# A change to a kernel

A Trainium2 kernel in Tile for eight cores. Each change is traced through the code before it is run; then its result is given, and at the end why.

## The inputs

From the reference program:

~~~python
D_MODEL = 1024
BATCH = 1
SEQ = 256
DEPTH = 1
ATT_HEADS = 8
HEAD_DIM = 64
ATT_WIDTH = ATT_HEADS * HEAD_DIM
CONV_GROUPS = 8
CONV_WIDTH = D_MODEL - ATT_WIDTH
CONV_K = 3
FFN_CONV_K = 3
D_FF = 2816
Q_BLOCK = 128
RMS_EPS = 1e-6
IN_COLS = 3 * ATT_WIDTH + 3 * CONV_WIDTH + 2 * D_MODEL
IN_SPLITS = (ATT_WIDTH, 2 * ATT_WIDTH, 3 * ATT_WIDTH,
             3 * ATT_WIDTH + CONV_WIDTH, 3 * ATT_WIDTH + 2 * CONV_WIDTH,
             3 * ATT_WIDTH + 3 * CONV_WIDTH, 3 * ATT_WIDTH + 3 * CONV_WIDTH + D_MODEL)
GDN_HEADS = 8
GDN_DK = 128
GDN_DV = 128
GDN_CONV = 4
GDN_CHUNK = 64
FOX_HEADS = 8
FOX_DH = 128
FOX_BLOCK = 128
D_FF_2 = 4 * D_MODEL
EPS = 1e-6
GDN_QK_W = GDN_HEADS * GDN_DK
GDN_V_W = GDN_HEADS * GDN_DV
FOX_W = FOX_HEADS * FOX_DH
IN_SPLITS_2 = (GDN_QK_W, GDN_QK_W, GDN_V_W, GDN_V_W, GDN_HEADS, GDN_HEADS,
             FOX_W, FOX_W, FOX_W, FOX_HEADS, D_MODEL, D_MODEL)
N_IN = sum(IN_SPLITS_2)
_drawn_inputs = setup_float32
def setup_float32(seed=0):
    out = dict(first_inputs(seed))
    for name, value in second_inputs(seed + 1).items():
        if name != "x":
            out[name + "_2"] = value
    return out
def setup_float32(seed=0):
    import zlib
    import numpy as np
    out = dict(_drawn_inputs(seed))
    spreads = {}
    factors = {'norm_mix_g_2': 7.848,
     'gdn_norm_g_2': 8.0,
     'fox_q_norm_g_2': 21.394,
     'fox_k_norm_g_2': 8.0,
     'norm_mlp_g_2': 16.811}
    for name, (base, spread) in spreads.items():
        noise = np.random.default_rng([zlib.crc32(name.encode()), seed]).standard_normal(out[name].shape)
        drawn = base * np.exp(spread * noise) if base else spread * noise
        out[name] = __import__('jax').numpy.asarray(drawn.astype(out[name].dtype))
    for name, factor in factors.items():
        out[name] = (out[name] * factor).astype(out[name].dtype)
    return out
def setup_inputs():
    return {k: jnp.asarray(v).astype(jnp.bfloat16) for k, v in setup_float32(0).items()}
~~~

## The kernel

This version passes the check below. Parts that the changes do not touch are left out, as marked.

~~~python
from concourse import mybir
import concourse.bass as bass
A = mybir.AluOpType
AF = mybir.ActivationFunctionType
AX = mybir.AxisListType
BF = mybir.dt.bfloat16
F32 = mybir.dt.float32
HF = mybir.dt.float16
ALL = ("core_a", "core_b", "hbm")
EPS = 1e-6
NEG = -1.0e30
def input_shard_spec():
    return {
        "conv_mix_w": (None, None, ALL),
        "w_att_branch": (None, None, ALL),
        "w_conv_branch": (None, None, ALL),
        "w_out": (None, ALL, None),
        "w_down": (None, ALL, None),
        "gdn_a_log_2": (None, ALL),
        "gdn_dt_bias_2": (None, ALL),
        "fox_f_bias_2": (None, ALL),
        "w_proj_gdn_2": (None, None, ALL),
# ... lines 23 to 27 left out
FF = (128, 128, 96)
FO = (0, 128, 256)
def kernel(tc, ins, outs):
    nc = tc.nc
    out = outs[0]
    V, S, G, T = nc.vector, nc.scalar, nc.gpsimd, nc.tensor
    with tc.sbuf_pool(name="w", bufs=1) as wp, tc.sbuf_pool(name="a", bufs=1) as ap, \
            tc.psum_pool(name="ps", bufs=4) as pp, tc.psum_pool(name="psb", bufs=4) as pq:
        tags = {}
        for grp in (("xt", "h2c_"), ("sqj", "part_r2", "part_r4", "part_r7", "part_r9"), ("xs", "fin"), ("hT", "ot"),
# ... lines 38 to 44 left out
        def sb(shape, dt, name):
            return ap.tile(shape, dt, name=name, tag=tags.get(name, name))
        def ps():
            return pp.tile([128, 512], F32, name="pst", tag="pst")
        def psb():
            return pq.tile([128, 512], F32, name="psu", tag="psu")
        def mm(o, l, r, start, stop):
            return T.matmul(o, lhsT=l, rhs=r, start=start, stop=stop, skip_group_check=True)
        def warm(n, after):
            t = psb()
            for i in range(n):
                d = mm(t[:], ones_d[:], ones_d[:].unsqueeze(1).broadcast_to([128, 4, 128]), True, True)
                if after is not None:
                    tc.add_manual_dep(d.ins, after.ins.name, NS, reason="fill")
        LE, GE, SI = "natural_log_exp_and_others", "gelu_apprx_tanh_and_others", "silu_and_others"
        NS = mybir.DependencyInfo(mybir.DependencyClass.NoSync, mybir.DependencyReason.DATA)
        phase = {"pre": None, "ops": []}
        def table(name, *after):
            ins = S.preload_act_table_set(name).ins
            if phase["pre"] is not None:
                tc.add_manual_dep(ins, phase["pre"].name, NS, reason="table order")
            for o in phase["ops"] + [i.ins for i in after]:
                tc.add_manual_dep(ins, o.name, NS, reason="table order")
            phase["pre"], phase["ops"] = ins, []
        def act(*a, **k):
            ins = S.activation(*a, **k).ins
            tc.add_manual_dep(ins, phase["pre"].name, NS, reason="table order")
            phase["ops"].append(ins)
        def w3(src, k=128):
            return src.rearrange("(a p) f -> p a f", p=k)
        xt = sb([128, 2, 1024], BF, "xt")
        nc.sync.dma_start(out=xt[:, 0, :], in_=ins["x"][0, 0:128, :])
        nc.scalar.dma_start(out=xt[:, 1, :], in_=ins["x"][0, 128:256, :])
        g0r = sb([8, 128], BF, "g0r")
# ... lines 79 to 81 left out
        nc.scalar.dma_start(out=cmr[:, 64:128], in_=ins["conv_mix_w"][0])
        table(LE)
        pid = nc.partition_id()
        wA = wp.tile([128, 8, 5, 128], BF, name="wA", tag="wA")
        win = w3(ins["w_in"][0])
        for t in (1, 0, 2):
            src = win[:, :, 0:3072].rearrange("p a (u t c) -> p a t u c", t=3, c=512)[:, :, t]
            for u in range(2):
                nc.sync.dma_start(out=wA[:, :, t, 64 * u:64 * u + 64], in_=src[:, :, u, bass.ds(pid * 64, 64)])
        cfr = sb([3, 2, 352], BF, "cfr")
        nc.sync.dma_start(out=cfr[:], in_=ins["conv_ffn_w"][0].rearrange("t (g f) -> t g f", g=2)[:, :, bass.ds(pid * 352, 352)])
        gcr = sb([4, 3, 128], BF, "gcr")
        nc.sync.dma_start(out=gcr[:], in_=ins["gdn_conv_w_2"][0].rearrange("t (s f) -> t s f", s=3)[:, :, bass.ds(pid * 128, 128)])
        for j in range(2):
            nc.sync.dma_start(out=wA[:, :, 3 + j, :], in_=win[:, :, bass.ds(pid * 128 + 3072 + 1024 * j, 128)])
        xl = sb([32, 1024], BF, "xl")
        nc.sync.dma_start(out=xl[:], in_=ins["x"][0, bass.ds(pid * 32, 32), :])
        wac = wp.tile([128, 8, 128], BF, name="wac")
        nc.sync.dma_start(out=wac[0:64], in_=w3(ins["w_att_branch"][0], 64))
        nc.sync.dma_start(out=wac[64:128], in_=w3(ins["w_conv_branch"][0], 64))
        wo = wp.tile([128, 1024], BF, name="wo")
        nc.sync.dma_start(out=wo[:], in_=ins["w_out"][0])
        wu = wp.tile([128, 8, 2, 352], BF, name="wu", tag="wB")
        wup = w3(ins["w_up"][0])
        for g in range(2):
            nc.sync.dma_start(out=wu[:, :, g, :], in_=wup[:, :, bass.ds(pid * 352 + 2816 * g, 352)])
        sm3 = sb([1, 3], BF, "sm3")
        for i, n in enumerate(("gdn_a_log_2", "gdn_dt_bias_2", "fox_f_bias_2")):
            nc.sync.dma_start(out=sm3[:, i:i + 1], in_=ins[n][:, :])
        SY = mybir.DependencyInfo(mybir.DependencyClass.Sync, mybir.DependencyReason.DATA)
        wd = wp.tile([128, 3, 1024], BF, name="wd")
        w2 = wp.tile([128, 8, 9, 128], BF, name="w2")
        w5 = wp.tile([128, 8, 3], BF, name="w5")
        wpa = wp.tile([128, 8, 128], BF, name="wpa")
        wpb = wp.tile([128, 8, 128], BF, name="wpb")
        wo2 = wp.tile([128, 1024], BF, name="wo2")
        late = {}
        win2 = w3(ins["w_in_2"][0])
        def load(opener, *names):
            for n in names:
                for d in late_loads(n):
                    tc.add_manual_dep(d.ins, opener.ins.name, SY, reason="load window")
        def late_loads(n):
            dma = nc.sync.dma_start
            if n == "wd":
                yield dma(out=wd[:, 0:2, :], in_=w3(ins["w_down"][0, 0:256, :]))
                yield dma(out=wd[0:96, 2, :], in_=ins["w_down"][0, 256:352, :])
            elif n == "w5":
                for i, o in enumerate((4096, 4104, 7184)):
                    yield dma(out=w5[:, :, i:i + 1], in_=win2[:, :, bass.ds(pid + o, 1)])
            elif n == "wpa":
                yield dma(out=wpa[:], in_=w3(ins["w_proj_gdn_2"][0]))
            elif n == "wpb":
                yield dma(out=wpb[:], in_=w3(ins["w_proj_fox_2"][0]))
            elif n == "wo2":
                yield dma(out=wo2[:], in_=ins["w_out_2"][0])
            elif n == "wu2":
                late[n] = wp.tile([128, 8, 512], BF, name="wu2", tag="wA")
                for h in range(2):
                    yield dma(out=late[n][:, 4 * h:4 * h + 4], in_=w3(ins["w_up_2"][0, 512 * h:512 * h + 512]))
            elif n == "wd2":
                late[n] = wp.tile([128, 4, 1024], BF, name="wd2", tag="wB")
                for h in range(2):
                    yield dma(out=late[n][:, 2 * h:2 * h + 2], in_=w3(ins["w_down_2"][0, 256 * h:256 * h + 256]))
            else:
                off = (0, 1024, 2048, 3072, 4112, 5136, 6160, 7192, 8216)[n]
                yield dma(out=w2[:, :, n, :], in_=win2[:, :, bass.ds(pid * 128 + off, 128)])
        def const(shape, dt, val, name):
            t = sb(shape, dt, name)
            V.memset(t[:], val)
            return t
        def tri(dt, keep, fill, pat, base, cm, name, op=A.is_ge):
            t = sb([128, 128], dt, name)
            G.memset(t[:], keep)
            G.affine_select(out=t[:], in_=t[:], pattern=[[pat, 128]], compare_op=op, fill=fill, base=base,
                            channel_multiplier=cm)
            return t
        ones_d = const([128, 128], BF, 1.0 / 1024, "ones_d")
        warm(14, None)
        ident = tri(BF, 0.0, 1.0, -1, 0, 1, "ident", A.not_equal)
        ones_h = const([128, 128], BF, 1.0 / 128, "ones_h")
        ones_1 = const([128, 128], BF, 1.0, "ones_1")
        neg1 = const([128, 128], BF, -1.0, "neg1")
        eps_t = const([128, 1], F32, EPS, "eps_t")
        one_t = const([128, 1], F32, 1.0, "one_t")
        m_st = tri(BF, 0.0, NEG, 1, -1, -1, "m_st")
        negl = tri(BF, -1.0, 0.0, -1, 0, 1, "negl")
        m_ps = tri(BF, 0.0, -NEG, -1, -1, 1, "m_ps")
        m_in = tri(BF, 0.0, NEG, 1, 0, -1, "m_in")
        m_fx = tri(BF, 0.0, NEG, -1, 0, 1, "m_fx")
        triu = tri(BF, 1.0, 0.0, 1, 0, -1, "triu")
# ... lines 173 to 178 left out
        for i, n in enumerate(("gdn_norm_g_2", "fox_q_norm_g_2", "fox_k_norm_g_2")):
            G.dma_start(out=grows[48 + i:49 + i, :], in_=ins[n][:, :])
        lm = sb([128, 7, 128], BF, "lm")
        G.memset(lm[:], -1.0)
        for l in range(7):
            bsz = 1 << l
            nb = 64 // bsz
            G.memset(lm[:, l, :].rearrange("p (b h w) -> p b h w", h=2, w=bsz)[:, :, 1, :], 0.0)
            v = lm[:, l, :].rearrange("p (b h w) -> p b h w", h=2, w=bsz)[:, :, 0, :]
            G.affine_select(out=v, in_=v, pattern=[[-2 * bsz, nb], [0, bsz]], compare_op=A.is_ge, fill=0.0, base=-bsz,
                            channel_multiplier=1)
# ... lines 190 to 195 left out
        rst = sb([128, 2], F32, "rst")
        act(rst[:], st[:], AF.Ln, bias=eps_t[:], scale=1.0 / 1024)
        act(rst[:], rst[:], AF.Exp, scale=-0.5)
        xs = sb([128, 2, 1024], HF, "xs")
        for b in range(2):
# ... lines 201 to 220 left out
        def proj(o, w, n=8):
            for k in range(n):
                mm(o, wA[:, k, w, :], hT[:, k, :], k == 0, k == n - 1)
# ... lines 224 to 226 left out
        with tc.collective(replica_groups=[list(range(8))], shared_outs=[recv[n][:] for n in recv],
                           sems=len(recv)) as cc:
            sems = dict(zip(recv, cc.sems))
            def bcast(n, src):
                inc = cc.remote_dma_broadcast_einops(recv[n][:], src[:], remote_sem=sems[n], repeat="R p f -> S p R f")
                cc.wait_inc(sems[n], inc, acquire=[recv[n][:]])
            def a2a(n, src):
                inc = cc.remote_dma_broadcast_einops(recv[n][:], src[:], remote_sem=sems[n],
                                                     rearrange="R p S f -> S p R f")
                cc.wait_inc(sems[n], inc, acquire=[recv[n][:]])
# ... lines 237 to 292 left out
            x0 = sb([128, 256], F32, "x0")
# ... lines 294 to 317 left out
            def merge(th, ya, yc, name, dt):
                t = sb([128, 512], F32, name + "_t")
                V.scalar_tensor_tensor(t[:, 256:512], th[:, 256:512], 1.0, yc, A.add, A.mult)
                V.scalar_tensor_tensor(t[:, 0:256], th[:, 0:256], 1.0, ya, A.add, A.mult)
                m = sb([128, 256], dt, name)
                V.tensor_tensor(m[:], t[:, 0:256], t[:, 256:512], A.add)
                return m
            def rows_out(n, act_, w, nk, scale, kr=None):
                part = sb([128, 8, 8, 32], recv[n].dtype, "part_" + n)
                cut = (0, 2, 4, 6, 7, 8)
                tl = [(psb if i % 2 else ps)() for i in range(5)]
                for k in range(nk):
                    kk = 128 if kr is None else kr[k]
                    for i in range(5):
                        for j in range(cut[i], cut[i + 1]):
                            o = 256 * (j - cut[i])
                            last = mm(tl[i][:, o:o + 256], w(k)[0:kk, 128 * j:128 * j + 128], act_(k)[0:kk],
                                      k == 0 and o == 0, k == nk - 1)
                for i in range(5):
                    j0, j1 = cut[i], cut[i + 1]
                    o = part[:, :, j0:j1, :].rearrange("p s j c -> p j s c")
                    src = tl[i][:, 0:256 * (j1 - j0)].rearrange("p (j s c) -> p j s c", s=8, c=32)
                    if i % 2 == 0:
                        S.activation(o, src, AF.Copy, scale=scale)
                    else:
                        V.tensor_scalar(o, src, scale, None, A.mult)
                a2a(n, part[:].rearrange("p s j c -> p s (j c)"))
                warm(10, last)
            def gb(c):
                return gT[:, c:c + 8].unsqueeze(2).broadcast_to([128, 8, 32])
            def v3(t):
                return t.rearrange("p (j c) -> p j c", c=32)
            def sumsq(src, name, fill):
                sq = sb([128, 256], BF, "sq_" + name)
                S.activation(sq[:], src, AF.Square)
                m = ps()
                for j in range(8):
                    last = mm(m[:, 0:32], ones_d[:], sq[:, 32 * j:32 * j + 32], j == 0, j == 7)
                warm(fill, last)
                r = sb([128, 32], F32, "rs_" + name)
                act(r[:], m[:, 0:32], AF.Ln, bias=eps_t[:])
                act(r[:], r[:], AF.Exp, scale=-0.5)
                return r[:].unsqueeze(1).broadcast_to([128, 8, 32])
            def rs_sum(n, *names):
                p = ps()
                for r in range(8):
                    first = mm(p[:, 0:256], ident[:], recv[n][:, r, :], r == 0, r == 7)
                    if r == 0:
                        load(first, *names)
                return p[:, 0:256]
            def residual(n, res, gpost, name, *names):
                p = rs_sum(n, *names)
                x1 = sb([128, 256], F32, "x_" + name)
                if gpost is None:
                    V.tensor_tensor(x1[:], p, res[:], A.add)
                    return x1
                og = sb([128, 256], F32, "og_" + name)
                r = sumsq(p, "a" + name, 7)
                V.tensor_tensor(v3(og[:]), v3(p), gb(gpost), A.mult)
                V.tensor_tensor(v3(og[:]), v3(og[:]), r, A.mult)
                V.tensor_tensor(x1[:], og[:], res[:], A.add)
                return x1
            def prenorm(x1, gpre, name):
                xg = sb([128, 256], F32, "xg_" + name)
                r = sumsq(x1[:], "b" + name, 13)
                V.tensor_tensor(v3(xg[:]), v3(x1[:]), gb(gpre), A.mult)
                h = sb([128, 256], HF, "h_" + name)
                V.tensor_tensor(v3(h[:]), v3(xg[:]), r, A.mult)
                return h
            def hall(n):
                t = recv[n][:].rearrange("p r (j c) -> p r j c", c=32)
                return lambda k: t[:, :, k, :]
            ypa, ypc = ps(), ps()
            for r in range(8):
                first = mm(ypa[:, 0:256], wac[0:64, r, :], recv["r1"][0:64, r, :], r == 0, r == 7)
                if r == 0:
                    load(first, "wd", 1)
                mm(ypc[:, 0:256], wac[64:128, r, :], recv["r1"][64:128, r, :], r == 0, r == 7)
            mg1 = merge(th1, ypa[:, 0:256], ypc[:, 0:256], "mg1", HF)
            rows_out("r2", lambda k: mg1[:], lambda k: wo[:], 1, 0.5)
            table(LE)
            x1 = residual("r2", x0, 8, "1", 0, 2, "w5")
            h1 = prenorm(x1, 16, "1")
            bcast("r3", h1)
            table(GE)
            h1a = hall("r3")
            f1 = sb([128, 3, 256], HF, "f1")
            us = sb([128, 6, 258], HF, "us")
# ... lines 406 to 409 left out
            for m in range(3):
                cps = []
                for g in (1, 0):
                    M = FF[m]
                    p = ps()
                    for k in range(8):
                        first = mm(p[0:M, 0:256], wu[:, k, g, FO[m]:FO[m] + M], h1a(k), k == 0, k == 7)
                        if m == 0 and g == 1 and k == 0:
                            load(first, 4, 5, 6, 3, 7, "wpa", "wpb")
                    i = g * 3 + m
                    if m < 2:
                        S.copy(us[:, i, 2:258], p[:, 0:256])
                        q, t0 = 2 * m + g, 12 + 3 * i
                        V.tensor_scalar(cvt[:, q, :], us[:, i, 0:256], gTc[:, t0:t0 + 1], None, A.mult)
                        V.scalar_tensor_tensor(cvt[:, q, :], us[:, i, 1:257], gTc[:, t0 + 1:t0 + 2], cvt[:, q, :],
                                               A.mult, A.add)
                        V.scalar_tensor_tensor(cva[:, q, :], us[:, i, 2:258], gTc[:, t0 + 2:t0 + 3], cvt[:, q, :],
                                               A.mult, A.add)
                        cps.append(cva[:, q, :])
                        continue
                    S.copy(us[0:M, i, 2:258], p[0:M, 0:256])
                    c = psb()
                    for t in range(3):
                        mm(c[0:M, 0:256], dg[0:M, 3 * g + t, 0:M], us[0:M, i, t:t + 256], t == 0, t == 2)
                    cps.append(c[0:M, 0:256])
                act(gl[0:M, m, :], cps[0], AF.Gelu_apprx_tanh)
                V.tensor_tensor(f1[0:M, m, :], cps[1], gl[0:M, m, :], A.mult)
            rows_out("r4", lambda k: f1[:, k, :], lambda k: wd[:, k, :], 3, 1.0, FF)
            table(LE)
            cbp = ps()
            mm(cbp[:, 0:3], ones_1[0:1, :], sm3[:], True, True)
            coef = sb([128, 2, 3], F32, "coef")
            biasr = sb([128, 2, 3], F32, "biasr")
            sgn = sb([128, 2, 3], F32, "sgn")
            V.memset(coef[:], 1.0)
            V.memset(coef[:, :, 1:2], -1.0)
            V.memset(biasr[:], 0.0)
            V.memset(sgn[:], -1.0)
            V.memset(sgn[:, :, 0:1], 1.0)
            ea = sb([128, 1], F32, "ea")
            act(ea[:], cbp[:, 0:1], AF.Exp)
            for b in range(2):
                V.tensor_scalar(coef[:, b, 0:1], ea[:], -1.0, None, A.mult)
                V.tensor_copy(biasr[:, b, 0:1], cbp[:, 1:2])
                V.tensor_scalar(biasr[:, b, 2:3], cbp[:, 2:3], -1.0, None, A.mult)
            x2 = residual("r4", x1, 24, "2", 8, "wo2")
            h2 = prenorm(x2, 32, "2")
            bcast("r5", h2)
            h2t = recv["r5"][:].rearrange("p r (j c) -> p r j c", c=32)
            def h2k(k):
                return h2t[:, :, k, :]
            def proj2(o, i):
                ins = [mm(o, w2[:, k, i, :], h2k(k), k == 0, k == 7) for k in range(8)]
                return ins[0]
            cv = sb([128, 3, 260], HF, "cv")
            V.memset(cv[:, :, 0:3], 0.0)
            sil = sb([128, 3, 256], HF, "sil")
            kp_ = ps()
            first = proj2(kp_[:, 0:256], 1)
            load(first, "wu2", "wd2")
            V.tensor_copy(cv[:, 1, 3:259], kp_[:, 0:256])
            sp_ = ps()
            for k in range(8):
                mm(sp_[0:3, 0:256], w5[:, k, :], h2k(k), k == 0, k == 7)
            g3f = sb([3, 256], F32, "g3f")
            S.copy(g3f[:], sp_[0:3, 0:256])
            def conv(i, c):
                for t in range(4):
                    mm(c, dg2[:, 4 * i + t, :], cv[:, i, t:t + 256], t == 0, t == 3)
            def silu(o, c, n, name):
                t = sb([128, n], F32, "sg_" + name)
                S.activation(t[:], c, AF.Abs)
                act(t[:], t[:], AF.Exp, scale=-1.0)
                act(t[:], t[:], AF.Ln, bias=one_t[:])
                V.scalar_tensor_tensor(t[:], c, 0.0, t[:], A.min, A.subtract)
                act(t[:], t[:], AF.Exp)
                V.tensor_tensor(o, c, t[:], A.mult)
            c = ps()
            conv(1, c[:, 0:256])
            silu(sil[:, 1, :], c[:, 0:256], 256, "k")
            sp_ = ps()
            for b in range(2):
                mm(sp_[:, 3 * b:3 * b + 3], g3f[:, 128 * b:128 * b + 128], ident_f[0:3, 0:3], True, True)
            u3 = sb([128, 6], F32, "u3")
            sgn2, bias2, coef2 = (t[:].rearrange("p a b -> p (a b)") for t in (sgn, biasr, coef))
            V.tensor_tensor(u3[:], sp_[:, 0:6], sgn2, A.mult)
            V.tensor_tensor(u3[:], u3[:], bias2, A.add)
            u3a = sb([128, 6], F32, "u3a")
            S.activation(u3a[:], u3[:], AF.Abs)
            act(u3a[:], u3a[:], AF.Exp, scale=-1.0)
            act(u3a[:], u3a[:], AF.Ln, bias=one_t[:])
            g3 = sb([128, 6], F32, "g3")
            V.scalar_tensor_tensor(g3[:], u3[:], 0.0, u3a[:], A.max, A.add)
            V.tensor_tensor(g3[:], g3[:], coef2, A.mult)
            gh = sb([128, 2, 6], BF, "gh")
            V.tensor_copy(gh[:, 0, :], g3[:])
            V.tensor_tensor(gh[:, 1, :], g3[:], gh[:, 0, :], A.subtract)
            def mmg(o, c, r, start, stop):
                for h in range(2):
                    mm(o, gh[:, h, c:c + 1].broadcast_to([128, 128]), r, start and h == 0, stop and h == 1)
            qk = sb([128, 2, 256], HF, "qk")
            nrm = sb([128, 512], F32, "nrm")
            sqq = sb([128, 512], HF, "sqq")
            def l2(i, n_):
                c = slice(256 * i, 256 * i + 256)
                V.tensor_tensor(sqq[:, c], sil[:, i, :], sil[:, i, :], A.mult)
                mm(n_[:, 0:256], ones_1[:], sqq[:, c], True, True)
                act(nrm[:, c], n_[:, 0:256], AF.Ln, bias=eps_t[:])
                act(nrm[:, c], nrm[:, c], AF.Exp, scale=-0.5)
                if i == 1:
                    V.tensor_tensor(qk[:, 1, :], sil[:, 1, :], nrm[:, c], A.mult)
                else:
                    V.scalar_tensor_tensor(qk[:, 0, :], sil[:, 0, :], 128.0 ** -0.5, nrm[:, c], A.mult, A.mult)
            l2(1, ps())
            gcp = ps()
            for h in range(2):
                mm(gcp[:, 0:6], triu[:], gh[:, h, :], h == 0, h == 1)
            for h in range(2):
                mm(gcp[:, 6:7], sl[:], gh[:, h, 0:1], False, h == 1)
            gc = sb([128, 7], F32, "gc")
            V.tensor_copy(gc[:], gcp[:, 0:7])
            e2p = ps()
            for b in range(2):
                sl_ = slice(128 * b, 128 * b + 128)
                mmg(e2p[:, sl_], 3 * b, triu[:], b == 0, False)
                mm(e2p[:, sl_], ident[:], m_ps[:], False, b == 1)
            ecol = sb([128, 4], F32, "ecol")
            E1 = sb([128, 256], F32, "E1")
            E2 = sb([128, 256], F32, "E2")
            act(ecol[:, 2:3], g3[:, 1:2], AF.Exp)
            act(ecol[:, 3:4], g3[:, 4:5], AF.Exp)
            for b in range(2):
                sl_ = slice(128 * b, 128 * b + 128)
                act(E2[:, sl_], e2p[:, sl_], AF.Exp, bias=gc[:, 3 * b:3 * b + 1], scale=-1.0)
            kkp = ps()
            Aa = sb([128, 256], BF, "AT")
            for b in range(2):
                sl_ = slice(128 * b, 128 * b + 128)
                mm(kkp[:, sl_], qk[:, 1, sl_], qk[:, 1, sl_], b == 0, b == 1)
            for b in range(2):
                sl_ = slice(128 * b, 128 * b + 128)
                V.scalar_tensor_tensor(Aa[:, sl_], kkp[:, sl_], ecol[:, 2 + b:3 + b], E2[:, sl_], A.mult, A.mult)
            Am = sb([128, 7, 256], BF, "ATm")
            for l in range(7):
                (V if l < 2 else G).tensor_tensor(
                    Am[:, l, :].rearrange("p (a b) -> p a b", a=2), Aa[:].rearrange("p (a b) -> p a b", a=2),
                    lm[:, l, :].unsqueeze(1).broadcast_to([128, 2, 128]), A.mult)
            TU = [[sb([128, 256], BF, "TU%d_%d" % (l % 2, b)) for b in range(2)] for l in range(7)]
            def evac(b, o, i):
                if b == 0:
                    V.tensor_copy(o, i)
                else:
                    S.copy(o, i)
            Ub = sb([128, 256], BF, "Ub")
            Ys = [[sb([128, 128], BF, "Y%d_%d" % (l % 2, b)) for b in range(2)] for l in range(7)]
            yps = [None, None]
            def put(b, l, t, u):
                S.copy(TU[l][b][:, 0:128], t[:, 0:128])
                V.tensor_copy(TU[l][b][:, 128:256], u[:, 0:128])
            for b in range(2):
                sl_ = slice(128 * b, 128 * b + 128)
                tT, tU = ps(), ps()
                mm(tT[:, 0:128], ident[:], ident[:], True, False)
                mm(tT[:, 0:128], ident[:], Am[:, 0, sl_], False, True)
                mm(tU[:, 0:128], ident[:], ident[:], True, False)
                mm(tU[:, 0:128], Am[:, 0, sl_], ident[:], False, True)
                put(b, 0, tT, tU)
            for l in range(1, 7):
                for b in range(2):
                    sl_ = slice(128 * b, 128 * b + 128)
                    yp = yps[b] = ps()
                    mm(yp[:, 0:128], ident[:], ident[:], True, False)
                    mm(yp[:, 0:128], Am[:, l, sl_], TU[l - 1][b][:, 128:256], False, True)
                for b in range(2):
                    evac(b, Ys[l][b][:], yps[b][:, 0:128])
                for b in range(2):
                    tU = ps()
                    if l < 6:
                        tT = ps()
                        mm(tU[:, 0:128], TU[l - 1][b][:, 0:128], Ys[l][b][:], True, True)
                        mm(tT[:, 0:128], Ys[l][b][:], TU[l - 1][b][:, 0:128], True, True)
                        put(b, l, tT, tU)
                    else:
                        mm(tU[:, 0:128], TU[l - 1][b][:, 0:128], Ys[l][b][:], True, True)
                        if b == 0:
                            V.tensor_scalar(Ub[:, 0:128], tU[:, 0:128], ecol[:, 2:3], None, A.mult)
                        else:
                            S.activation(Ub[:, 128:256], tU[:, 0:128], AF.Copy, scale=ecol[:, 3:4])
            for i in (2, 0):
                p = psb()
                proj2(p[:, 0:256], i)
                V.tensor_copy(cv[:, i, 3:259], p[:, 0:256])
            for i in (2, 0):
                c = psb()
                conv(i, c[:, 0:256])
                silu(sil[:, i, :], c[:, 0:256], 256, "qxv"[i])
            ktp = psb()
            for b in range(2):
                sl_ = slice(128 * b, 128 * b + 128)
                mm(ktp[:, sl_], qk[:, 1, sl_], ident[:], b == 0, False)
                mm(ktp[:, 256 + 128 * b:384 + 128 * b], sil[:, 2, sl_], ident[:], False, b == 1)
            kd = sb([128, 128], BF, "kd")
            ke = sb([128, 128], BF, "ke")
            act(ecol[:, 0:1], gc[:, 3:4], AF.Exp)
            act(ecol[:, 1:2], gc[:, 6:7], AF.Exp)
            vtk = sb([128, 256], BF, "vtk")
            S.activation(kd[:], ktp[:, 0:128], AF.Copy, scale=ecol[:, 1:2])
            S.activation(ke[:], ktp[:, 128:256], AF.Copy, scale=ecol[:, 0:1])
            S.copy(vtk[:], ktp[:, 256:512])
            l2(0, psb())
            e1p = psb()
            for b in range(2):
                sl_ = slice(128 * b, 128 * b + 128)
                mmg(e1p[:, sl_], 3 * b, triu[:], b == 0, False)
                mm(e1p[:, sl_], ident[:], m_in[:], False, False)
            mmg(e1p[:, 256:384], 3, triu[:], False, True)
            ngc = sb([128, 6], F32, "ngc")
            V.tensor_scalar(ngc[:], gc[:, 0:6], -1.0, None, A.mult)
            for b in range(2):
                sl_ = slice(128 * b, 128 * b + 128)
                act(E1[:, sl_], e1p[:, sl_], AF.Exp, bias=ngc[:, 3 * b:3 * b + 1])
            qdw = sb([128, 128], F32, "qdw")
            act(qdw[:], e1p[:, 256:384], AF.Exp)
            kqp = psb()
            for b in range(2):
                sl_ = slice(128 * b, 128 * b + 128)
                mm(kqp[:, sl_], qk[:, 1, sl_], qk[:, 0, sl_], b == 0, b == 1)
            atn = sb([128, 256], BF, "atn")
            V.tensor_tensor(atn[:], kqp[:, 0:256], E1[:], A.mult)
            qd = sb([128, 128], BF, "qd")
            V.tensor_tensor(qd[:], qk[:, 0, 128:256], qdw[:], A.mult)
            fp = psb()
            proj2(fp[:, 0:256], 4)
            proj2(fp[:, 256:512], 5)
            fsq = sb([128, 512], BF, "fsq")
            S.activation(fsq[:], fp[:], AF.Square)
            fnp = psb()
            mm(fnp[:], ones_h[:], fsq[:], True, True)
            fn = sb([128, 512], F32, "fn")
            act(fn[:], fnp[:], AF.Ln, bias=eps_t[:])
            act(fn[:], fn[:], AF.Exp, scale=-0.5)
            gqs = sb([128, 1], F32, "gqs")
            V.tensor_scalar(gqs[:], gT[:, 49:50], 128.0 ** -0.5, None, A.mult)
            fqk = sb([128, 512], HF, "fqk")
            V.scalar_tensor_tensor(fqk[:, 0:256], fp[:, 0:256], gqs[:, 0:1], fn[:, 0:256], A.mult, A.mult)
            V.scalar_tensor_tensor(fqk[:, 256:512], fp[:, 256:512], gT[:, 50:51], fn[:, 256:512], A.mult, A.mult)
            fvp = psb()
            proj2(fvp[:, 0:256], 6)
            fvf = sb([128, 256], HF, "fvf")
            V.tensor_copy(fvf[:], fvp[:, 0:256])
            fvp = psb()
            for b in range(2):
                mm(fvp[:, 128 * b:128 * b + 128], fvf[:, 128 * b:128 * b + 128], ident[:], True, True)
            fvt = sb([128, 256], HF, "fvt")
            S.copy(fvt[:], fvp[:, 0:256])
            scp = psb()
            mmg(scp[:, 0:128], 2, triu[:], True, False)
            mm(scp[:, 0:128], ident[:], m_fx[:], False, False)
            mmg(scp[:, 128:256], 2, triu[:], False, False)
            mmg(scp[:, 256:384], 2, ones_1[:], False, False)
            mmg(scp[:, 256:384], 5, triu[:], False, False)
            mm(scp[:, 256:384], ident[:], m_fx[:], False, False)
            mm(scp[:, 0:128], fqk[:, 0:128], fqk[:, 256:384], False, False)
            mm(scp[:, 128:384], fqk[:, 128:256], fqk[:, 256:512], False, True)
            zp = psb()
            proj2(zp[:, 0:256], 3)
            sz = sb([128, 256], F32, "sz")
            silu(sz[:], zp[:, 0:256], 256, "z")
            vnp, vnq, kcp = ps(), ps(), ps()
            mm(vnp[:, 0:128], Ub[:, 0:128], vtk[:, 0:128], True, True)
            vn = sb([128, 256], BF, "vn")
            V.tensor_copy(vn[:, 0:128], vnp[:, 0:128])
            mm(kcp[:, 0:128], ke[:], Ub[:, 128:256], True, True)
            mm(vnq[:, 0:128], Ub[:, 128:256], vtk[:, 128:256], True, True)
            kcT = sb([128, 128], BF, "kcT")
            S.copy(kcT[:], kcp[:, 0:128])
            v2f = sb([128, 128], F32, "v2f")
            S.copy(v2f[:], vnq[:, 0:128])
            s1p = ps()
            mm(s1p[:, 0:128], kd[:], vn[:, 0:128], True, True)
# ... lines 690 to 695 left out
            mm(oap[:, 0:128], vn[:, 0:128], atn[:, 0:128], True, False)
            mm(oap[:, 128:256], s1[:], qd[:], False, False)
            mm(oap[:, 128:256], vn[:, 128:256], atn[:, 128:256], False, True)
            osq = sb([128, 256], BF, "osq")
# ... lines 700 to 702 left out
            on = sb([128, 256], F32, "on")
            act(on[:], onp[:, 0:256], AF.Ln, bias=eps_t[:])
            act(on[:], on[:], AF.Exp, scale=-0.5)
            oz = sb([128, 256], F32, "oz")
            V.scalar_tensor_tensor(oz[:], oap[:, 0:256], gT[:, 48:49], sz[:], A.mult, A.mult)
            oa = sb([128, 256], BF, "oa")
            V.tensor_tensor(oa[:], oz[:], on[:], A.mult)
            mx = sb([128, 2], F32, "mx")
            V.tensor_reduce(mx[:, 0:1], scp[:, 0:128], axis=AX.X, op=A.max, negate=True)
            V.tensor_reduce(mx[:, 1:2], scp[:, 128:384], axis=AX.X, op=A.max, negate=True)
            pr = sb([128, 384], HF, "pr")
            rsum = sb([128, 2], F32, "rsum")
            act(pr[:, 0:128], scp[:, 0:128], AF.Exp, bias=mx[:, 0:1], accum_out=rsum[:, 0:1])
            act(pr[:, 128:384], scp[:, 128:384], AF.Exp, bias=mx[:, 1:2], accum_out=rsum[:, 1:2])
            rin = sb([128, 2], F32, "rin")
            V.reciprocal(rin[:], rsum[:])
            V.tensor_scalar(pr[:, 0:128], pr[:, 0:128], rin[:, 0:1], None, A.mult)
            V.tensor_scalar(pr[:, 128:384], pr[:, 128:384], rin[:, 1:2], None, A.mult)
            ptp = psb()
            for b in range(3):
                mm(ptp[:, 128 * b:128 * b + 128], pr[:, 128 * b:128 * b + 128], ident[:], True, True)
            pt = sb([128, 384], HF, "pt")
            V.tensor_copy(pt[:], ptp[:, 0:384])
            obp = psb()
            mm(obp[:, 0:256], fvt[:, 0:128], pt[:, 0:256], True, False)
            mm(obp[:, 128:256], fvt[:, 128:256], pt[:, 256:384], False, True)
            ob = sb([128, 256], BF, "ob")
            S.copy(ob[:], obp[:, 0:256])
            bcast("r6b", ob)
            bcast("r6a", oa)
            g2p = psb()
            proj2(g2p[:, 0:256], 7)
            proj2(g2p[:, 256:512], 8)
            table(SI)
            th2 = sb([128, 512], F32, "th2")
            act(th2[:], g2p[:], AF.Tanh, scale=0.5)
            table(LE)
            ypa, ypc = ps(), ps()
            for r in range(8):
                mm(ypc[:, 0:256], wpb[:, r, :], recv["r6b"][:, r, :], r == 0, r == 7)
            for r in range(8):
                mm(ypa[:, 0:256], wpa[:, r, :], recv["r6a"][:, r, :], r == 0, r == 7)
            mg2 = merge(th2, ypa[:, 0:256], ypc[:, 0:256], "mg2", BF)
            rows_out("r7", lambda k: mg2[:], lambda k: wo2[:], 1, 0.5)
            x3 = residual("r7", x2, None, "3")
            h3 = prenorm(x3, 40, "3")
            bcast("r8", h3)
# ... lines 750 to 760 left out
            xo = sb([128, 256], BF, "xo")
            V.tensor_tensor(xo[:], p, x3[:], A.add)
            xtm = sb([32, 1024], BF, "xtm")
            for hf in range(2):
# ... lines 765 to 768 left out
                if hf == 0:
                    S.copy(xtm[:, 0:512], p[0:32, :])
                else:
                    V.tensor_copy(xtm[:, 512:1024], p[0:32, :])
            bcast("r10", xtm)
# ... lines 774 to 777 left out
~~~

## The check

Each version is built for the chip and then run in the instruction-level simulator with its race detector on. The run must end, and the outputs must be finite and agree with the reference within bounds. A version can fail by a data race, a semaphore race, a deadlock, NaN or inf, wrong values, a read of memory that it has not written, or a refusal by the build. The simulator fills memory that was never written with NaN and refuses most reads of bytes that still belong to an earlier tile. Tile gives a tile its slot at its first write; tiles of one tag take their slots in the order in which the code first writes them, while other ready work may be reordered; a deadlock over slots is found when the kernel is built. The race detector takes semaphore waits and drains, with what follows from them, as order. Queue order serves between TensorE's matmuls and transposes, except in the row-tile case below; on another engine it does not order a compute instruction's write after an earlier compute instruction's read, whatever the distance. It also counts as data races, when nothing orders them, two engines on one PSUM bank and 32-partition quadrant, reads included; two matmuls from different row tiles of one tiling mode into one bank and quadrant; and two Pool instructions in which different Q7 cores both read or both write the same 16 partitions, the cores being counted from each operand's start partition. A wait on an engine's compute instruction covers its earlier compute instructions. Most reads of SBUF or PSUM bytes last written under another tensor's name are refused, padding included.

## Change 1, to the kernel above

~~~diff
--- before.py
+++ after.py
@@ -103,8 +103,7 @@
         nc.sync.dma_start(out=wo[:], in_=ins["w_out"][0])
         wu = wp.tile([128, 8, 2, 352], BF, name="wu", tag="wB")
         wup = w3(ins["w_up"][0])
-        for g in range(2):
-            nc.sync.dma_start(out=wu[:, :, g, :], in_=wup[:, :, bass.ds(pid * 352 + 2816 * g, 352)])
+        nc.sync.dma_start(out=wu[:, :, 1, :], in_=wup[:, :, bass.ds(pid * 352 + 2816, 352)])
         sm3 = sb([1, 3], BF, "sm3")
         for i, n in enumerate(("gdn_a_log_2", "gdn_dt_bias_2", "fox_f_bias_2")):
             nc.sync.dma_start(out=sm3[:, i:i + 1], in_=ins[n][:, :])
@@ -126,6 +125,8 @@
             if n == "wd":
                 yield dma(out=wd[:, 0:2, :], in_=w3(ins["w_down"][0, 0:256, :]))
                 yield dma(out=wd[0:96, 2, :], in_=ins["w_down"][0, 256:352, :])
+            elif n == "wu0":
+                yield dma(out=wu[:, :, 0, :], in_=wup[:, :, bass.ds(pid * 352, 352)])
             elif n == "w5":
                 for i, o in enumerate((4096, 4104, 7184)):
                     yield dma(out=w5[:, :, i:i + 1], in_=win2[:, :, bass.ds(pid + o, 1)])
@@ -396,7 +397,7 @@
             mg1 = merge(th1, ypa[:, 0:256], ypc[:, 0:256], "mg1", HF)
             rows_out("r2", lambda k: mg1[:], lambda k: wo[:], 1, 0.5)
             table(LE)
-            x1 = residual("r2", x0, 8, "1", 0, 2, "w5")
+            x1 = residual("r2", x0, 8, "1", "wu0", "w5", 0)
             h1 = prenorm(x1, 16, "1")
             bcast("r3", h1)
             table(GE)
@@ -415,7 +416,7 @@
                     for k in range(8):
                         first = mm(p[0:M, 0:256], wu[:, k, g, FO[m]:FO[m] + M], h1a(k), k == 0, k == 7)
                         if m == 0 and g == 1 and k == 0:
-                            load(first, 4, 5, 6, 3, 7, "wpa", "wpb")
+                            load(first, 2, 3, 7, 4, 5, 6)
                     i = g * 3 + m
                     if m < 2:
                         S.copy(us[:, i, 2:258], p[:, 0:256])
@@ -436,23 +437,26 @@
                 V.tensor_tensor(f1[0:M, m, :], cps[1], gl[0:M, m, :], A.mult)
             rows_out("r4", lambda k: f1[:, k, :], lambda k: wd[:, k, :], 3, 1.0, FF)
             table(LE)
-            cbp = ps()
-            mm(cbp[:, 0:3], ones_1[0:1, :], sm3[:], True, True)
+            sg3 = sb([1, 2, 3], BF, "sg3")
+            V.memset(sg3[:], 0.0)
+            V.memset(sg3[:, 0, :], -1.0)
+            V.memset(sg3[:, 0, 0:1], 1.0)
+            V.tensor_copy(sg3[:, 1, 0:1], sm3[:, 1:2])
+            V.tensor_scalar(sg3[:, 1, 2:3], sm3[:, 2:3], -1.0, None, A.mult)
+            cbp = psb()
+            mm(cbp[:, 0:1], ones_1[0:1, :], sm3[:, 0:1], True, False)
+            for i in range(2):
+                mm(cbp[0:3, 4 + i:5 + i], sg3[:, i, :], ones_1[0:1, 0:1], False, i == 1)
             coef = sb([128, 2, 3], F32, "coef")
-            biasr = sb([128, 2, 3], F32, "biasr")
-            sgn = sb([128, 2, 3], F32, "sgn")
             V.memset(coef[:], 1.0)
             V.memset(coef[:, :, 1:2], -1.0)
-            V.memset(biasr[:], 0.0)
-            V.memset(sgn[:], -1.0)
-            V.memset(sgn[:, :, 0:1], 1.0)
+            gsc = sb([3, 2], F32, "gsc")
+            V.tensor_copy(gsc[:], cbp[0:3, 4:6])
             ea = sb([128, 1], F32, "ea")
             act(ea[:], cbp[:, 0:1], AF.Exp)
             for b in range(2):
                 V.tensor_scalar(coef[:, b, 0:1], ea[:], -1.0, None, A.mult)
-                V.tensor_copy(biasr[:, b, 0:1], cbp[:, 1:2])
-                V.tensor_scalar(biasr[:, b, 2:3], cbp[:, 2:3], -1.0, None, A.mult)
-            x2 = residual("r4", x1, 24, "2", 8, "wo2")
+            x2 = residual("r4", x1, 24, "2", 8, "wpa", "wpb", "wo2")
             h2 = prenorm(x2, 32, "2")
             bcast("r5", h2)
             h2t = recv["r5"][:].rearrange("p r (j c) -> p r j c", c=32)
@@ -472,7 +476,7 @@
             for k in range(8):
                 mm(sp_[0:3, 0:256], w5[:, k, :], h2k(k), k == 0, k == 7)
             g3f = sb([3, 256], F32, "g3f")
-            S.copy(g3f[:], sp_[0:3, 0:256])
+            S.activation(g3f[:], sp_[0:3, 0:256], AF.Identity, scale=gsc[:, 0:1], bias=gsc[:, 1:2])
             def conv(i, c):
                 for t in range(4):
                     mm(c, dg2[:, 4 * i + t, :], cv[:, i, t:t + 256], t == 0, t == 3)
@@ -490,19 +494,17 @@
             sp_ = ps()
             for b in range(2):
                 mm(sp_[:, 3 * b:3 * b + 3], g3f[:, 128 * b:128 * b + 128], ident_f[0:3, 0:3], True, True)
-            u3 = sb([128, 6], F32, "u3")
-            sgn2, bias2, coef2 = (t[:].rearrange("p a b -> p (a b)") for t in (sgn, biasr, coef))
-            V.tensor_tensor(u3[:], sp_[:, 0:6], sgn2, A.mult)
-            V.tensor_tensor(u3[:], u3[:], bias2, A.add)
+            u3 = sp_[:, 0:6]
+            coef2 = coef[:].rearrange("p a b -> p (a b)")
             u3a = sb([128, 6], F32, "u3a")
-            S.activation(u3a[:], u3[:], AF.Abs)
+            S.activation(u3a[:], u3, AF.Abs)
             act(u3a[:], u3a[:], AF.Exp, scale=-1.0)
             act(u3a[:], u3a[:], AF.Ln, bias=one_t[:])
             g3 = sb([128, 6], F32, "g3")
-            V.scalar_tensor_tensor(g3[:], u3[:], 0.0, u3a[:], A.max, A.add)
-            V.tensor_tensor(g3[:], g3[:], coef2, A.mult)
+            V.scalar_tensor_tensor(u3a[:], u3, 0.0, u3a[:], A.max, A.add)
+            V.tensor_tensor(g3[:], u3a[:], coef2, A.mult)
             gh = sb([128, 2, 6], BF, "gh")
-            V.tensor_copy(gh[:, 0, :], g3[:])
+            V.tensor_tensor(gh[:, 0, :], u3a[:], coef2, A.mult)
             V.tensor_tensor(gh[:, 1, :], g3[:], gh[:, 0, :], A.subtract)
             def mmg(o, c, r, start, stop):
                 for h in range(2):
@@ -519,7 +521,7 @@
                 if i == 1:
                     V.tensor_tensor(qk[:, 1, :], sil[:, 1, :], nrm[:, c], A.mult)
                 else:
-                    V.scalar_tensor_tensor(qk[:, 0, :], sil[:, 0, :], 128.0 ** -0.5, nrm[:, c], A.mult, A.mult)
+                    G.scalar_tensor_tensor(qk[:, 0, :], sil[:, 0, :], 128.0 ** -0.5, nrm[:, c], A.mult, A.mult)
             l2(1, ps())
             gcp = ps()
             for h in range(2):
@@ -546,17 +548,18 @@
             for b in range(2):
                 sl_ = slice(128 * b, 128 * b + 128)
                 mm(kkp[:, sl_], qk[:, 1, sl_], qk[:, 1, sl_], b == 0, b == 1)
+            Am = sb([128, 7, 256], BF, "ATm")
             for b in range(2):
                 sl_ = slice(128 * b, 128 * b + 128)
                 V.scalar_tensor_tensor(Aa[:, sl_], kkp[:, sl_], ecol[:, 2 + b:3 + b], E2[:, sl_], A.mult, A.mult)
-            Am = sb([128, 7, 256], BF, "ATm")
-            for l in range(7):
+                V.tensor_tensor(Am[:, 0, sl_], Aa[:, sl_], lm[:, 0, :], A.mult)
+            for l in range(1, 7):
                 (V if l < 2 else G).tensor_tensor(
                     Am[:, l, :].rearrange("p (a b) -> p a b", a=2), Aa[:].rearrange("p (a b) -> p a b", a=2),
                     lm[:, l, :].unsqueeze(1).broadcast_to([128, 2, 128]), A.mult)
             TU = [[sb([128, 256], BF, "TU%d_%d" % (l % 2, b)) for b in range(2)] for l in range(7)]
-            def evac(b, o, i):
-                if b == 0:
+            def evac(b, l, o, i):
+                if b == 0 or l < 4:
                     V.tensor_copy(o, i)
                 else:
                     S.copy(o, i)
@@ -564,7 +567,7 @@
             Ys = [[sb([128, 128], BF, "Y%d_%d" % (l % 2, b)) for b in range(2)] for l in range(7)]
             yps = [None, None]
             def put(b, l, t, u):
-                S.copy(TU[l][b][:, 0:128], t[:, 0:128])
+                (V.tensor_copy if l < 4 else S.copy)(TU[l][b][:, 0:128], t[:, 0:128])
                 V.tensor_copy(TU[l][b][:, 128:256], u[:, 0:128])
             for b in range(2):
                 sl_ = slice(128 * b, 128 * b + 128)
@@ -581,7 +584,7 @@
                     mm(yp[:, 0:128], ident[:], ident[:], True, False)
                     mm(yp[:, 0:128], Am[:, l, sl_], TU[l - 1][b][:, 128:256], False, True)
                 for b in range(2):
-                    evac(b, Ys[l][b][:], yps[b][:, 0:128])
+                    evac(b, l, Ys[l][b][:], yps[b][:, 0:128])
                 for b in range(2):
                     tU = ps()
                     if l < 6:
@@ -595,14 +598,25 @@
                             V.tensor_scalar(Ub[:, 0:128], tU[:, 0:128], ecol[:, 2:3], None, A.mult)
                         else:
                             S.activation(Ub[:, 128:256], tU[:, 0:128], AF.Copy, scale=ecol[:, 3:4])
+            table(SI)
             for i in (2, 0):
                 p = psb()
                 proj2(p[:, 0:256], i)
-                V.tensor_copy(cv[:, i, 3:259], p[:, 0:256])
+                (S.copy if i == 0 else V.tensor_copy)(cv[:, i, 3:259], p[:, 0:256])
             for i in (2, 0):
                 c = psb()
                 conv(i, c[:, 0:256])
-                silu(sil[:, i, :], c[:, 0:256], 256, "qxv"[i])
+                act(sil[:, i, :], c[:, 0:256], AF.Silu)
+            zp = psb()
+            proj2(zp[:, 0:256], 3)
+            sz = sb([128, 256], F32, "sz")
+            act(sz[:], zp[:, 0:256], AF.Silu)
+            g2p = psb()
+            proj2(g2p[:, 0:256], 7)
+            proj2(g2p[:, 256:512], 8)
+            th2 = sb([128, 512], F32, "th2")
+            act(th2[:], g2p[:], AF.Tanh, scale=0.5)
+            table(LE)
             ktp = psb()
             for b in range(2):
                 sl_ = slice(128 * b, 128 * b + 128)
@@ -637,7 +651,7 @@
             atn = sb([128, 256], BF, "atn")
             V.tensor_tensor(atn[:], kqp[:, 0:256], E1[:], A.mult)
             qd = sb([128, 128], BF, "qd")
-            V.tensor_tensor(qd[:], qk[:, 0, 128:256], qdw[:], A.mult)
+            G.tensor_tensor(qd[:], qk[:, 0, 128:256], qdw[:], A.mult)
             fp = psb()
             proj2(fp[:, 0:256], 4)
             proj2(fp[:, 256:512], 5)
@@ -671,10 +685,6 @@
             mm(scp[:, 256:384], ident[:], m_fx[:], False, False)
             mm(scp[:, 0:128], fqk[:, 0:128], fqk[:, 256:384], False, False)
             mm(scp[:, 128:384], fqk[:, 128:256], fqk[:, 256:512], False, True)
-            zp = psb()
-            proj2(zp[:, 0:256], 3)
-            sz = sb([128, 256], F32, "sz")
-            silu(sz[:], zp[:, 0:256], 256, "z")
             vnp, vnq, kcp = ps(), ps(), ps()
             mm(vnp[:, 0:128], Ub[:, 0:128], vtk[:, 0:128], True, True)
             vn = sb([128, 256], BF, "vn")
@@ -727,16 +737,9 @@
             mm(obp[:, 0:256], fvt[:, 0:128], pt[:, 0:256], True, False)
             mm(obp[:, 128:256], fvt[:, 128:256], pt[:, 256:384], False, True)
             ob = sb([128, 256], BF, "ob")
-            S.copy(ob[:], obp[:, 0:256])
+            V.tensor_copy(ob[:], obp[:, 0:256])
             bcast("r6b", ob)
             bcast("r6a", oa)
-            g2p = psb()
-            proj2(g2p[:, 0:256], 7)
-            proj2(g2p[:, 256:512], 8)
-            table(SI)
-            th2 = sb([128, 512], F32, "th2")
-            act(th2[:], g2p[:], AF.Tanh, scale=0.5)
-            table(LE)
             ypa, ypc = ps(), ps()
             for r in range(8):
                 mm(ypc[:, 0:256], wpb[:, r, :], recv["r6b"][:, r, :], r == 0, r == 7)
~~~

### Trace

1. The hunks in order.
   - `wu`: only half g=1 is loaded at start; a new branch `"wu0"` writes `wu[:, :, 0, :]`.
   - The load lists at r2, r3 and r4 change, and so do the openers of `w2` slices, `wpa`, `wpb`.
   - `cbp` moves to `psb()`. `sg3` [1,2,3] BF and `gsc` [3,2] F32 are new; `biasr`, `sgn` and `u3` go.
   - `g3f` is made by an Identity activation. The softplus reads PSUM `sp_`. `gh[:, 0]` is computed directly.
   - `qk[:, 0]` and `qd` move to Pool.
   - `Am` level 0 is written per b. `evac` and `put` pick their engine by l.
   - A `table(SI)` phase now holds Silu for q, v and z plus the `th2` Tanh; the later blocks go. `ob` is copied by V.

2. Loads. Which slices does each consumer need, and are all issued once? r1 gives "wd" and 1; r2 gives "wu0", "w5", 0; r3 gives 2, 3, 7, 4, 5, 6; r4 gives 8, "wpa", "wpb", "wo2"; r5 gives "wu2", "wd2". Slices 0 to 8 each occur once. `proj2` first runs after `bcast("r5", h2)`, past all of these in program order, so each read has an earlier write. `wpb` and `wpa` are first read in the r6 sums.

3. `wu0`: the DMA writes source columns pid*352 to pid*352+351, as g=0 did; g=1 keeps the +2816. The FFN loop reads g=1 first, then g=0, with `wu[:, k, g, FO[m]:FO[m] + M]`. Both follow `residual("r2", ...)`. The opener is the first matmul of the r2 sum, which needs nothing of `wu`. There is no cycle, and the tile name is the same. `wd2`, of the same tag wB, is first written at r5 after every `wu` reader.

4. The gate constants. Row 0 of `sg3` becomes (1, -1, -1): memset 0, memset -1 over row 0, memset 1 at element 0. Row 1 becomes (dt_bias, 0, -f_bias). All six elements are written before use. The matmul with lhsT `sg3[:, i, :]` ([1,3]) and rhs `ones_1[0:1, 0:1]` ([1,1]) gives [3,1] in `cbp[0:3, 4+i]`. So `gsc[:,0]` is the sign and `gsc[:,1]` the bias, per gate. The old `u3` was x*sgn + biasr with the same numbers. Row 1 starts 6 bytes in, a multiple of the bf16 size.

5. Do the accumulate flags hurt? `mm(cbp[:, 0:1], ..., True, False)` has M=128, so it clears the bits of the bank in all four quadrants. The Trainium skill's PSUM page says that a later matmul without the first flag overwrites where the bit is clear. Columns 4 and 5 have clear bits, so i=0 and i=1 each overwrite their own column. All have K=1 at partition 0, hence one row tile start, and TensorE writes land in issue order. V reads `cbp[0:3, 4:6]` and S reads `cbp[:, 0:1]` in one bank; Tile serializes that pair.

6. `S.activation(g3f[:], sp_[0:3, 0:256], AF.Identity, scale=gsc[:, 0:1], bias=gsc[:, 1:2])`: [3,1] fp32 pointers on three partitions starting at 0, PSUM in, SBUF out. Pointer scale and bias are legal. It carries no table edge, and the ScalarE page lists identity as filler in every set. `gsc` is written before it.

7. Softplus. `sp_[:, 0:6]` receives two start=True matmuls on columns 0:3 and 3:6; the second clears bits, not data, so both halves stand. S reads it by Abs, then V by `scalar_tensor_tensor(u3a, u3, 0.0, u3a, A.max, A.add)`: one PSUM tensor input, the other in SBUF, with an in-place output of equal pattern. Then `g3` is u3a*coef2 in fp32 and `gh[:, 0]` is the same product rounded to bf16, which equals the old copy of `g3`. The residual in `gh[:, 1]` is unchanged. `coef2` keeps coef[:, b, 0] = -exp(a_log), all six elements being set by memset and overwrite. The value of `g3` is the same as before.

8. Pool operations. `G.scalar_tensor_tensor(qk[:, 0, :], sil[:, 0, :], ..., nrm[:, c], ...)` and `G.tensor_tensor(qd...)` take only SBUF operands, so the ban on PSUM for Pool is not met. All operands start at partition 0 with 128 partitions, so each core stays on its own 16. The second reads what the first wrote in the same core's partitions, and Tile's dependency covers it too. The Trainium skill does not say whether Pool accepts the two-op form with a constant, which leaves a small doubt.

9. `Am`: for b=0, `Am[:, 0, 0:128] = Aa[:, 0:128] * lm[:, 0, :]`, then b=1 the other half; shapes are all [128,128]. The loop 1..6 writes the rest, l=1 on V and 2..6 on Pool. Seven levels are covered, and `Aa` is complete before l=1.

10. `evac(b, l, ...)`: the only call now passes l. Trips: l=1 both on V; l=3 both on V; l=4 b=1 on S; l=6 likewise. `put` at l=0..3 uses V for both halves, at l=4 and 5 S and V. Each reads its own PSUM tile. TU[l] shares a tag with TU[l-2], whose last readers are the level l-1 matmuls issued before. The engine choice alters no value.

11. The SI phase. Could the table edges close a loop? `table(SI)` follows the acts listed since the last LE: `ea`, the sums of squares, k's silu, u3a, `l2(1)`, ecol 2 and 3, `E2`. None needs a later tile. The SI acts need `proj2` 2, 0, 3, 7, 8 and the convs, in `psb` tiles: p, p, c, c, zp, g2p. With four slots, zp waits for the first p's copy and g2p for the second's. Neither copy depends on the table. `ktp` waits for the first c's Silu, which, of the table edges, waits only for `table(SI)`. Program order satisfies every edge.

12. Removed and moved pieces. `sz` is read in `oz`, `th2` in `merge`; both are now written earlier, so they live longer. `fn`, `E1` and `qdw` are first written inside that span. Would a shared tag make one wait for the other? Lines 38 to 44, which hold most tag groups, are left out. The printed groups do not name `sz` or `th2`, so nothing shown makes such a wait. No `wait_inc` disappears: the two broadcasts keep their order, and `g2p` between them and the sums carried none.

13. Values: AF.Silu equals c*sigmoid(c), which the old chain computed by log and exp; Tanh was already run under the same set. `sil` is fp16, whose rounding is unchanged. `S.copy` for cv i=0 writes columns 3:259 of its row; columns 0:3 come from the memset. Copy and Square operations that stray into the SI phase are served by filler functions.

14. `ob` by `V.tensor_copy` reads one PSUM bank and writes bf16 to SBUF, legal. The SBUF growth is a few bytes against the tiles removed, so no sum is needed.

15. Weighing: no printed line yields a wrong value, an unordered access or an unwritten read. The riskiest new access is the read of `cbp[0:3, 4:6]`, closed by `mm(cbp[:, 0:1], ..., True, False)` clearing the bits before the two overwriting columns. What remains is the unseen tag list under the moved `sz` and `th2`, which could only show as a slot deadlock, and the Pool form of the two-op instruction. The forecast is a pass.

Verdict before the run: it passes the check (chance of passing: 85 in 100).

### Result

The version was refused by the build.

~~~text
ValueError: I-1185: Engine Pool is invalid for TensorScalarPtr instruction. Must be DVE. A scalar_tensor_tensor runs only on the Vector engine (DVE), and the compiler refuses the program. Use nc.vector.scalar_tensor_tensor
~~~

## Trying a fix

Step 8 left open the form that I-1185 refuses: `G.scalar_tensor_tensor` in the else arm of `l2` becomes TensorScalarPtr on Pool, which must run on DVE. `V.scalar_tensor_tensor` keeps both multiplications in one rounding. No other printed Pool call has that form; `qd` is a plain `G.tensor_tensor` and stays.

~~~diff
--- before.py
+++ after.py
@@ -522,5 +522,5 @@
                     V.tensor_tensor(qk[:, 1, :], sil[:, 1, :], nrm[:, c], A.mult)
                 else:
-                    G.scalar_tensor_tensor(qk[:, 0, :], sil[:, 0, :], 128.0 ** -0.5, nrm[:, c], A.mult, A.mult)
+                    V.scalar_tensor_tensor(qk[:, 0, :], sil[:, 0, :], 128.0 ** -0.5, nrm[:, c], A.mult, A.mult)
             l2(1, ps())
             gcp = ps()
~~~

The patched line is the one that the kernel ran before the change, with the same operands, so the refusal should go. It adds no tile and no slot use, and Tile orders the Vector write before the Pool read in `qd`. The remaining risk is a fault behind the refusal: the longer lives of `sz` and `th2` against tag groups in left-out lines, or the new accesses to `cbp`. A pass is likelier. Chance of passing: 80 in 100.

The patched version passed the check.

The run confirms that the refusal is gone; the patched version passed in the simulator and was not run on a chip. The patch cures the fault by giving up one part of the change, the move of the `qk[:, 0, :]` product to Pool; `qd` stays there. "keeps both multiplications in one rounding" is not shown: the lines show one instruction with two `A.mult` operations, not how it rounds between them.

## Why change 1 failed

The rule comes from the message: an instruction form has to be one that its engine runs, and the build checks this wherever the operands lie. All operands of the refused call are in SBUF, which Pool can reach, and that does not help. Before the change, `V.scalar_tensor_tensor(qk[:, 0, :], ...)` kept the form on the Vector engine, and the patched version puts it back there.

On a chip. The build refuses this version, so no program exists and nothing reaches a chip.

The trace in hindsight. Step 8 went wrong. It checked memory space and the cores' partitions, and left the question of whether Pool has the instruction as "a small doubt". Step 15 carried that doubt into a forecast of a pass. Being reachable by Pool was treated as being executable by Pool.

The printed code gave a hint, though no proof. In the printed lines of the passing kernel every `scalar_tensor_tensor` is on `V`, while the elementwise work on Pool, the `Am` levels from 2 up, uses `tensor_tensor`. The refusal itself is known only from the message.

Step 15 also named the read of `cbp[0:3, 4:6]` as the riskiest new access. The accumulate flags were traced correctly there, and the patched version keeps those lines, but the new pair of engine and instruction form was the greater risk.

To carry over. When a change moves an instruction to another engine, check that this engine accepts that very instruction form, apart from whether it can reach the operands; here Pool accepts `tensor_tensor`, and `scalar_tensor_tensor` on Pool is refused.
